# A change to a kernel

A Trainium2 kernel in Tile. Each change is traced through the code before it is run; then its result is given, and at the end why.

## The inputs

From the reference program:

~~~python
D_MODEL = 1024
BATCH = 1
SEQ = 2048
DEPTH = 2
N_EVEN = (DEPTH + 1) // 2
N_ODD = DEPTH // 2
NSA_HEADS = 8
NSA_KV_HEADS = 2
NSA_GROUP = NSA_HEADS // NSA_KV_HEADS
NSA_HEAD_DIM = 64
NSA_WIDTH = NSA_HEADS * NSA_HEAD_DIM
NSA_KV_WIDTH = NSA_KV_HEADS * NSA_HEAD_DIM
CMP_BLOCK = 32
CMP_STRIDE = 16
SLC_BLOCK = 64
SLC_TOPK = 8
WINDOW = 512
Q_BLOCK = 128
FORCE_BONUS = 1e4
NEG_INF = -1e30
SGU_GROUPS = 8
SGU_GROUP_DIM = 64
SGU_WIDTH = SGU_GROUPS * SGU_GROUP_DIM
SGU_CHUNK = 128
CONV_WIDTH = D_MODEL
CONV_KERNEL = 31
RMS_EPS = 1e-6
LN_EPS = 1e-5
EVEN_SPLIT_SIZES = (NSA_WIDTH, NSA_KV_WIDTH, NSA_KV_WIDTH, NSA_KV_WIDTH, NSA_KV_WIDTH,
                    NSA_KV_WIDTH, NSA_KV_WIDTH, 3 * NSA_HEADS, NSA_WIDTH,
                    SGU_WIDTH, SGU_WIDTH, SGU_WIDTH)
EVEN_IN_WIDTH = sum(EVEN_SPLIT_SIZES)
EVEN_MIX_WIDTH = NSA_WIDTH + SGU_WIDTH
kernel_name = "nsa_sgu_conformer_hybrid"
_first_inputs = setup_inputs
_narrow_inputs = setup_inputs
~~~

The reference program's inputs, by name, type and shape:

~~~text
x: float32 [1, 2048, 1024]
norm_pre: float32 [2, 1024]
norm_post: float32 [2, 1024]
even_w_in: float32 [1, 1024, 3352]
even_cmp_k_pe: float32 [1, 32, 64]
even_cmp_k_w1: float32 [1, 2048, 64]
even_cmp_k_w2: float32 [1, 64, 64]
even_cmp_v_pe: float32 [1, 32, 64]
even_cmp_v_w1: float32 [1, 2048, 64]
even_cmp_v_w2: float32 [1, 64, 64]
even_sgu_ln_g: float32 [1, 512]
even_sgu_ln_b: float32 [1, 512]
even_sgu_w: float32 [1, 8, 128, 128]
even_sgu_b: float32 [1, 8, 128]
even_w_out: float32 [1, 1024, 1024]
odd_w_in: float32 [1, 1024, 3072]
odd_dw_w: float32 [1, 31, 1024]
odd_dw_b: float32 [1, 1024]
odd_ln_g: float32 [1, 1024]
odd_ln_b: float32 [1, 1024]
odd_w_out: float32 [1, 1024, 1024]
~~~

## The kernel

This version passes the check below. Parts that the changes do not touch are left out, as marked.

~~~python
from contextlib import ExitStack
import concourse.bass as bass
import concourse.tile as tile
from concourse import mybir
from concourse.masks import make_identity
from concourse._compat import with_exitstack
F32 = mybir.dt.float32
F32R = mybir.dt.float32r
I32 = mybir.dt.int32
BF16 = mybir.dt.bfloat16
AF = mybir.ActivationFunctionType
ALU = mybir.AluOpType
AX = mybir.AxisListType
PSUM = bass.MemoryType.PSUM
DRAM = bass.MemoryType.DRAM
P = 128
S = 2048
D = 1024
KT = D // P
NT = S // P
HALF = 1024
NEG = -1e30
LOWEST = -3e38
PICKED = 1e30
TAPS = 31
RMS_EPS = 1e-6
LN_EPS = 1e-5
# ... lines 28 to 33 stand in the diff
        cuts[-2] = cuts[-1] - (cuts[-1] - cuts[-3]) // 2
    return list(zip(cuts, cuts[1:]))
class Halves:
    def __init__(self, parts):
        self.parts = parts
    def __getitem__(self, i):
        p, k, *rest = i
        return self.parts[k // 4][(p, k % 4, *rest)]
def merge(a, na, b, nb):
    ia = ib = 0
    while a is not None or b is not None:
        if b is None or (a is not None and ia * nb <= ib * na):
            if next(a, merge) is merge:
                a = None
            ia += 1
        else:
            if next(b, merge) is merge:
                b = None
            ib += 1
class Trunk:
    def __init__(self, ctx, tc, args):
        self.tc, self.nc, self.a, self.ctx = tc, tc.nc, args, ctx
        self.n = 0
        self.turns = 0
    def name(self, s):
        self.n += 1
        return f"{s}_{self.n}"
    def pool(self, ctx, name, bufs=1, space=None, side=None):
        kw = {} if space is None else {"space": space}
        if space is not DRAM:
            kw["reuse_waits"] = "tile"
        if side:
            kw["side"] = side
        return ctx.enter_context(self.tc.tile_pool(name=name, bufs=bufs, **kw))
    def tile(self, pool, shape, dt, tag, bufs=None):
        kw = {} if bufs is None else {"bufs": bufs}
        return pool.tile(shape, dt, name=self.name(tag), tag=tag, **kw)
    def split(self, hi, lo, src, hi_eng, lo_eng):
        if hi_eng is self.nc.scalar:
            self.nc.scalar.copy(hi, src)
        else:
            hi_eng.tensor_copy(hi, src)
        lo_eng.tensor_tensor(lo, src, hi.bitcast(F32), ALU.subtract)
    def rstd(self, pool, out, mean_sq, eps):
        v = self.nc.vector
        shape = list(out.shape)
        x = self.tile(pool, shape, F32, "rs_x", 2)
        i = self.tile(pool, shape, I32, "rs_i", 2)
        t = self.tile(pool, shape, F32, "rs_t", 2)
        v.tensor_scalar(x, mean_sq, eps, None, ALU.add)
        v.tensor_scalar(i, x.bitcast(I32), 1, None, ALU.logical_shift_right)
        v.tensor_scalar(out.bitcast(I32), i, -1, 0x5F3759DF, ALU.mult, ALU.add)
        v.tensor_scalar(x, x, -0.5, None, ALU.mult)
        for _ in range(3):
            v.tensor_tensor(t, out, out, ALU.mult)
            v.tensor_tensor(t, t, x, ALU.mult)
            v.scalar_tensor_tensor(out, t, 1.5, out, ALU.add, ALU.mult)
    def load_w(self, pool, pieces):
        nc = self.nc
        n = sum(p.shape[1] for p in pieces)
        raw = self.tile(pool, [P, KT, n], F32, "wraw", 1)
        o = 0
        for p in pieces:
            w = p.shape[1]
            nc.sync.dma_start(raw[:, :, o:o + w], p.rearrange("(k p) n -> p k n", p=P))
            o += w
        hi = self.tile(pool, [P, KT, n], F32R, "whi")
        lo = self.tile(pool, [P, KT, n], F32R, "wlo")
        self.split(hi, lo, raw, nc.scalar, nc.gpsimd)
        return hi, lo
    def dense_T(self, w, c0, hs):
        nc = self.nc
        whi, wlo = w
        outs = []
        for hhi, hlo in hs:
            o = self.tile(self.ps, [P, 512], F32, "A")
            for k in range(KT):
                wk = slice(c0, c0 + P)
                nc.tensor.matmul(o, whi[:, k, wk], hhi[:, k], start=(k == 0), stop=False)
                nc.tensor.matmul(o, whi[:, k, wk], hlo[:, k], start=False, stop=False)
                nc.tensor.matmul(o, wlo[:, k, wk], hhi[:, k], start=False, stop=(k == KT - 1))
            outs.append(o)
        return outs
    def dense_N(self, out, h, t0, w, c0, n):
        nc = self.nc
        whi, wlo = w
        hhi, hlo = h
        for k in range(KT):
            nc.tensor.matmul(out, hhi[:, k, t0:t0 + P], whi[:, k, c0:c0 + n],
                             start=(k == 0), stop=False)
            nc.tensor.matmul(out, hhi[:, k, t0:t0 + P], wlo[:, k, c0:c0 + n],
                             start=False, stop=False)
            nc.tensor.matmul(out, hlo[:, k, t0:t0 + P], whi[:, k, c0:c0 + n],
                             start=False, stop=(k == KT - 1))
    def load_rows(self, pool, rows, tags=None, tag="xin", bufs=4, pair_bufs=1):
# ... lines 129 to 135 stand in the diff
                x = pair[:, j % 2]
            self.nc.sync.dma_start(x, r)
            xs.append(x)
        return xs
    def normed_T(self, pool, xs, g, bufs, tags=("hhi", "hlo")):
        nc = self.nc
        n = 2 * KT // len(tags)
        parts = [self.tile(pool, [P, n, 512], F32R, t, bufs) for t in tags]
        hhi, hlo = parts if len(tags) == 2 else (Halves(parts[0:2]), Halves(parts[2:4]))
        ss = self.tile(pool, [P, 4], F32, "nss", 2)
        rs = self.tile(pool, [P, 4], F32, "nrs", 2)
        for j, x in enumerate(xs):
            junk = self.tile(pool, [P, D], BF16, "junk")
            nc.scalar.activation(junk, x, AF.Square, scale=1.0 / 32, accum_out=ss[:, j:j + 1])
        self.rstd(pool, rs, ss, RMS_EPS)
        for j, x in enumerate(xs):
            nc.vector.tensor_scalar(x, x, rs[:, j:j + 1], None, ALU.mult)
        for k in range(KT):
            pt = self.tile(self.ps, [P, 512], F32, "T", 2)
            for j in range(4):
                nc.tensor.transpose(pt[:, P * j:P * j + P], xs[j][:, P * k:P * k + P], self.ident)
            nc.scalar.activation(hhi[:, k], pt, AF.Copy, scale=g[:, k:k + 1])
            nc.vector.scalar_tensor_tensor(hlo[:, k], pt, g[:, k:k + 1], hhi[:, k].bitcast(F32),
                                           ALU.mult, ALU.subtract)
        return hhi, hlo
    def setup(self):
        nc, a = self.nc, self.a
        c = self.c = self.pool(self.ctx, "const")
        dr = self.dr = self.pool(self.ctx, "spill", 1, DRAM)
        self.q_d = dr.tile([2, 512, S], F32, name="q_d", tag="q_d")
        self.ksw_d = dr.tile([2, 256, S], F32, name="ksw_d", tag="ksw_d")
        self.vsw_d = dr.tile([S, 4, P], F32, name="vsw_d", tag="vsw_d")
        self.kvc_d = dr.tile([256, S], F32, name="kvc_d", tag="kvc_d")
# ... lines 169 to 182 stand in the diff
            self.nc.sync.dma_start(self.gpre[:, l], self.a["norm_pre"][l].rearrange("(k p) -> p k", p=P))
    def setup_sgu(self, pool):
        nc, a = self.nc, self.a
        wn = self.tile(pool, [P, D], F32, "xin", 4).rearrange("p (g j) -> p g j", g=8)
        nc.sync.dma_start(wn, a["even_sgu_w"][0].rearrange("g i j -> i g j"))
        nc.gpsimd.affine_select(out=wn, in_=wn, pattern=[[0, 8], [-1, P]], compare_op=ALU.is_ge,
                                fill=0.0, base=0, channel_multiplier=1)
        self.sw_hi = pool.tile([P, 8, P], F32R, name="sw_hi", tag="sw_hi")
        self.sw_lo = pool.tile([P, 8, P], F32R, name="sw_lo", tag="sw_lo")
        for q in range(2):
            pt = self.tile(self.ps, [P, 512], F32, "T", 2)
            for g in range(4):
                nc.tensor.transpose(pt[:, P * g:P * g + P], wn[:, 4 * q + g], self.ident)
            v = lambda t: t[:, 4 * q:4 * q + 4].rearrange("p g i -> p (g i)")
            self.split(v(self.sw_hi), v(self.sw_lo), pt, nc.scalar, nc.vector)
        self.sb = pool.tile([P, 8], F32, name="sb", tag="sb")
        nc.sync.dma_start(self.sb, a["even_sgu_b"][0].rearrange("g i -> i g"))
        self.sg = pool.tile([P, 2, 512], F32, name="sg", tag="sg")
        nc.sync.dma_start(self.sg[:, 0], a["even_sgu_ln_g"][0:1].partition_broadcast(P) if False
                          else a["even_sgu_ln_g"][0:1, :].to_broadcast([P, 512]))
        nc.sync.dma_start(self.sg[:, 1], a["even_sgu_ln_b"][0:1, :].to_broadcast([P, 512]))
    def project(self, half):
        nc, a = self.nc, self.a
        W = a["even_w_in"][0]
        t0 = half * HALF
        hp = self.hp
        col = lambda c0, n: W[:, c0:c0 + n]
        rows = lambda s: [a["x"][0, r:r + P, :] for r in range(s, s + 512, P)]
        x0 = self.load_rows(hp, rows(t0))
        wv = [self.load_w(self.wp, [col(C_V, 256)])]
        x1 = self.load_rows(hp, rows(t0 + 512), ("vhi", "vlo"))
        if half == 0:
            self.load_gpre()
        hs = [self.normed_T(hp, x, self.gpre[:, 0], 2) for x in (x0, x1)]
        if half == 0:
            self.setup_sgu(hp)
        def plain_T(w, c0, dst):
            for c, o in enumerate(self.dense_T(w, c0, hs)):
                st = self.tile(hp, [P, 512], F32, "stage", 4)
                nc.scalar.copy(st, o)
                nc.sync.dma_start(dst[:, t0 + 512 * c:t0 + 512 * c + 512], st)
        def split_T(w, c0, dst, f, scale):
            for c, o in enumerate(self.dense_T(w, c0, hs)):
                hi = self.tile(hp, [P, 512], F32R, "sthi", 2)
                lo = self.tile(hp, [P, 512], F32R, "stlo", 2)
                s = slice(t0 + 512 * c, t0 + 512 * c + 512)
                nc.scalar.mul(hi, o, scale)
                nc.vector.scalar_tensor_tensor(lo, o, scale, hi.bitcast(F32), ALU.mult, ALU.subtract)
                nc.sync.dma_start(dst[0, f:f + P, s], hi.bitcast(F32))
                nc.sync.dma_start(dst[1, f:f + P, s], lo.bitcast(F32))
        gvs = [self.tile(hp, [P, 4, 512], F32, "gv", 2) for _ in range(2)]
        wv.append(self.load_w(self.wp, [col(C_V + 256, 256)]))
        for i, w in enumerate(wv):
            for t in range(8):
                o = self.tile(self.ps, [P, 512], F32, "A")
                self.dense_N(o[:, :256], hs[t // 4], P * (t % 4), w, 0, 256)
                nc.scalar.activation(gvs[t // 4][:, t % 4, 256 * i:256 * i + 256], o[:, :256],
                                     AF.Gelu_apprx_tanh)
        w = self.load_w(self.wp, [col(C_KC, 256)])
# ... lines 242 to 244 left out
        for c in range(2):
# ... lines 246 to 248 left out
            rs = self.tile(hp, [P, 4], F32, "brs", 2)
            for t in range(4):
                st = self.tile(hp, [P, 6], F32, "bst", 2)
                nc.vector.bn_stats(st, gvs[c][:, t])
                nc.vector.bn_aggr(mv[:, t], st)
            self.rstd(hp, rs, mv[:, :, 1], LN_EPS)
            for t in range(4):
                v = gvs[c][:, t]
                nc.vector.tensor_scalar(v, v, mv[:, t, 0:1], rs[:, t:t + 1], ALU.subtract, ALU.mult)
                nc.vector.tensor_tensor(v, v, self.sg[:, 0], ALU.mult)
                nc.vector.tensor_tensor(v, v, self.sg[:, 1], ALU.add)
                self.split(vhi[:, t], vlo[:, t], v, nc.scalar, nc.vector)
            halves.append((vhi, vlo))
            if c == 0:
                w = self.load_w(self.wp, [col(C_KS, P), col(C_KW, P)])
                for ty in range(2):
                    split_T(w, P * ty, self.ksw_d, P * ty, 1.0)
            for g in range(8):
                o = self.tile(self.ps, [P, 512], F32, "A")
                for n, (wt, vt) in enumerate(((self.sw_hi, vhi), (self.sw_hi, vlo), (self.sw_lo, vhi))):
                    nc.tensor.matmul(o[:, :256], wt[:, g], vt[:, :, 64 * g:64 * g + 64],
                                     start=(n == 0), stop=(n == 2))
                nc.vector.tensor_scalar(gvs[c][:, :, 64 * g:64 * g + 64],
                                        o[:, :256].rearrange("p (n d) -> p n d", d=64),
                                        self.sb[:, g:g + 1], 0.5, ALU.add, ALU.mult)
        w = self.load_w(self.wp, [col(C_VS, P), col(C_VW, P + 24)])
        for t in range(8):
            o = self.tile(self.ps, [P, 512], F32, "A")
            self.dense_N(o[:, :280], hs[t // 4], P * (t % 4), w, 0, 280)
            kt = half * 8 + t
            st = self.tile(hp, [P, 4, P], F32R, "vstage", 2)
            self.split(st[:, :, 0:64], st[:, :, 64:128], o[:, :256].rearrange("p (y d) -> p y d", d=64),
                       nc.scalar, nc.vector)
            nc.sync.dma_start(self.vsw_d[P * kt:P * kt + P], st.bitcast(F32))
            nc.scalar.activation(self.gates[:, kt], o[:, 256:280], AF.Tanh, scale=0.5)
            nc.vector.tensor_scalar(self.gates[:, kt], self.gates[:, kt], 1.0, 0.25, ALU.add, ALU.mult)
        comp = self.compress(hp) if half == 1 else iter(())
        next(comp, None)
        for i in range(2):
            w = self.load_w(self.wp, [col(C_Q + 256 * i, 256)])
            for j in range(2):
                f = 256 * i + P * j
                split_T(w, P * j, self.q_d, f, 0.125)
                next(comp, None)
        for i in range(4):
            if i % 2 == 0:
                wu = self.load_w(self.wp, [col(C_U + P * i, 256)])
                wz = self.load_w(self.wp, [col(C_ZB + P * i, 256)])
            gu = []
            for c, o in enumerate(self.dense_T(wu, P * (i % 2), hs)):
                st = self.tile(hp, [P, 512], F32, "stage", 4)
                nc.scalar.activation(st, o, AF.Gelu_apprx_tanh)
                gu.append(st)
            for c, o in enumerate(self.dense_T(wz, P * (i % 2), hs)):
                st = gu[c]
                th = self.tile(hp, [P, 512], F32, "th", 2)
                nc.scalar.activation(th, o, AF.Tanh, scale=0.5)
                nc.vector.scalar_tensor_tensor(th, th, 1.0, o, ALU.add, ALU.mult)
                nc.vector.tensor_tensor(st, st, th, ALU.mult)
                pt = self.tile(self.ps, [P, 512], F32, "T", 2)
                for j in range(4):
                    nc.tensor.transpose(pt[:, P * j:P * j + P],
                                        gvs[c][:, j, P * i:P * i + P], self.ident)
# ... lines 312 to 317 left out
        for i in range(2):
            w = self.load_w(self.wp, [col(C_ZA + 256 * i, 256)])
            for j in range(2):
                f = 256 * i + P * j
                for c, o in enumerate(self.dense_T(w, P * j, hs)):
                    st = self.tile(hp, [P, 512], F32, "stage", 4)
                    th = self.tile(hp, [P, 512], F32, "th", 2)
# ... lines 325 to 328 left out
    def compress(self, pool):
# ... lines 330 to 334 left out
        for ty, nm in enumerate(("k", "v")):
            w2 = self.tile(pool, [P, P], F32, "w2")
# ... lines 337 to 343 left out
            src = self.tile(pool, [P, S], F32, "vhi")
            nc.sync.dma_start(src, self.kvc_d[P * ty:P * ty + P, :])
            w1d = a[f"even_cmp_{nm}_w1"][0].rearrange("(l d) e -> d l e", d=64)
            for l in range(0, 32, 8):
                raw, bhi, blo = part(F32), part(F32R), part(F32R)
# ... lines 349 to 371 left out
            h = self.tile(pool, [P, P], F32, "hs")
            th = self.tile(pool, [P, P], F32, "cth")
# ... lines 374 to 378 left out
            o1 = self.tile(self.ps, [P, 512], F32, "A")
            nc.tensor.transpose(o1[:, :P], h, self.ident)
            hs = self.tile(pool, [P, P], F32, "cth")
            nc.scalar.copy(hs, o1[:, :P])
            o2 = self.tile(self.ps, [P, 512], F32, "A")
# ... lines 384 to 396 left out
    def attention_consts(self, c):
# ... lines 398 to 400 left out
        nc.gpsimd.affine_select(out=self.winm[:, :P], in_=self.winm[:, :P], pattern=[[1, P]],
                                compare_op=ALU.is_gt, fill=NEG, base=0, channel_multiplier=-1)
        nc.gpsimd.affine_select(out=self.winm[:, 512:], in_=self.winm[:, 512:], pattern=[[-1, P]],
                                compare_op=ALU.is_ge, fill=NEG, base=0, channel_multiplier=1)
        self.cmpm = c.tile([P, 248], F32, name="cmpm", tag="cmpm")
        nc.gpsimd.memset(self.cmpm, 0.0)
        nc.gpsimd.affine_select(out=self.cmpm, in_=self.cmpm, pattern=[[-16, 248]],
                                compare_op=ALU.is_ge, fill=NEG, base=16 * 120 - 31,
                                channel_multiplier=1)
        self.rowok = c.tile([P, 1], F32, name="rowok", tag="rowok")
        nc.gpsimd.memset(self.rowok, 1.0)
        nc.gpsimd.affine_select(out=self.rowok, in_=self.rowok, pattern=[[0, 1]],
                                compare_op=ALU.is_ge, fill=0.0, base=-31, channel_multiplier=1)
        self.bonus = c.tile([P, NT, 32], F32, name="bonus", tag="bonus")
        nc.gpsimd.memset(self.bonus, 0.0)
        for u in range(2):
            r = slice(64 * u, 64 * u + 64)
            nc.gpsimd.affine_select(out=self.bonus[r], in_=self.bonus[r], pattern=[[2, NT], [-1, 32]],
                                    compare_op=ALU.is_ge, fill=NEG, base=u, channel_multiplier=0)
            flat = self.bonus[r].rearrange("p t j -> p (t j)")
# ... lines 421 to 423 left out
    def load_q(self, qt):
        nc, ap = self.nc, self.ap_
        hi = self.tile(ap, [P, 8, P], F32R, "qhi", 3)
        lo = self.tile(ap, [P, 4, P], F32R, "qlo", 3)
        src = self.q_d[:, :, P * qt:P * qt + P].rearrange("y (h d) t -> y d h t", d=64)
# ... lines 429 to 433 left out
    def load_kv(self, c):
        nc = self.nc
        s = slice(512 * c, 512 * c + 512)
        src = self.ksw_d[:, :, s].rearrange("x (y g d) t -> x g d y t", g=2, d=64)
# ... lines 438 to 443 left out
    def scores(self, out, q, g, r, K, ks):
        nc = self.nc
        hi, lo = q
        rows = slice(64 * g, 64 * g + 64)
# ... lines 448 to 452 left out
    def stage_c(self, qt, g, q):
# ... lines 454 to 457 left out
        o = self.tile(self.ps, [P, 4, P], F32, "A", 3)
# ... lines 459 to 471 left out
        if qt >= 4:
            pad = self.tile(ap, [P, 132], F32, "pad", 2)
            tmp = self.tile(ap, [P, P], F32, "ctmp", 2)
            imp = self.tile(ap, [P, 32], F32, "imp", 2)
            half = self.tile(ap, [P, 33], F32, "half", 2)
# ... lines 477 to 479 left out
            acc = pad[:, 1:129]
# ... lines 481 to 498 left out
    def stage_s(self, qt, g, pair, q, bm, out):
# ... lines 500 to 510 left out
        for r in range(2):
            h = 2 * pair + r
            n = end - w0
            for i, (s, e) in enumerate(pieces(w0, end)):
                o = self.tile(self.ps, [P, 512], F32, "A", 3)
                self.scores(o[:, :e - s], q, g, h, self.K[:, 1], slice(s, e))
                m0 = 640 - n + s - w0
# ... lines 518 to 522 left out
                o = self.tile(self.ps, [P, 512], F32, "A", 3)
# ... lines 524 to 550 left out
    def stage_v(self, qt, g, pair, Pc, Ps, Pw):
# ... lines 552 to 559 left out
        def turn(i):
# ... lines 561 to 567 left out
            hi = self.tile(ap, [P, 512], F32R, "pth", 5)
            lo = self.tile(ap, [P, 512], F32R, "ptl", 5)
# ... lines 570 to 572 left out
            else:
                raw = self.tile(ap, [P, 512], F32, "ptr", 2)
# ... lines 575 to 580 left out
        for i in range(0, len(items) + LAG, 2):
# ... lines 582 to 584 left out
            if i >= 0:
                hi, lo = ready.pop(i)
# ... lines 587 to 604 left out
    def attention(self):
# ... lines 606 to 609 left out
        def front(i):
# ... lines 611 to 613 left out
            if p == 0:
                if g == 0:
                    while loaded[0] <= qt // 4:
# ... lines 617 to 623 left out
        for i, (qt, g, p) in enumerate(units):
            if p == 0:
                front(i + 4)
            if i == len(units) - EARLY:
                early = self.wout_early()
            if i >= len(units) - EARLY:
                next(early, None)
# ... lines 631 to 633 left out
            if prev is None:
                for _ in s:
                    pass
# ... lines 637 to 641 left out
        for _ in self.stage_v(*prev):
            pass
    def wout_pieces(self, W, raws, places, which, w, lo):
        nc = self.nc
        w = w if w else {}
        for i in which:
            n, h = divmod(i, 2)
            w[n, h] = [self.tile(pool, [P, 4, 512], F32R, tag) for pool, tag in places[i]]
            pool, tag, *bufs = raws[i]
            raw = self.tile(pool, [P, 4, 512], F32, tag, *bufs)
            nc.sync.dma_start(raw, W[512 * h:512 * h + 512, 512 * n:512 * n + 512]
                              .rearrange("(k p) n -> p k n", p=P))
            self.split(*w[n, h], raw, nc.scalar, lo)
        return w
    def wout_early(self):
        nc = self.nc
        self.w1 = {(0, h): [self.tile(self.w1p, [P, 4, 512], F32R, f"w{h}{p}") for p in "hl"] for h in range(2)}
        for k in range(KT):
            hi, lo = (t[:, k % 4] for t in self.w1[0, k // 4])
            raw = self.tile(self.ap_, [P, 512], F32, "ptr", 2)
            nc.sync.dma_start(raw, self.a["even_w_out"][0][P * k:P * k + P, 0:512])
            self.split(hi, lo, raw, nc.scalar, nc.gpsimd)
            yield
    def out_project(self, lhs, w, gpost, scale, resid, write):
        nc, pool = self.nc, self.lp
        hhi, hlo = lhs
        ys = []
        for n in range(2):
            y = self.tile(self.ps, [P, 512], F32, "A")
            for k in range(KT):
                wh, wl = (part[:, k % 4] for part in w[n, k // 4])
                nc.tensor.matmul(y, hhi[:, k], wh, start=(k == 0), stop=False)
                nc.tensor.matmul(y, hhi[:, k], wl, start=False, stop=False)
                nc.tensor.matmul(y, hlo[:, k], wh, start=False, stop=(k == KT - 1))
            ys.append(y)
            yield
        x = self.tile(pool, [P, D], F32, "x", 5)
        nc.sync.dma_start(x, resid)
        ss = self.tile(pool, [P, 2], F32, "oss", 2)
        rs = self.tile(pool, [P, 1], F32, "ors", 2)
        junk = self.tile(pool, [P, D], BF16, "junk")
        t = self.tile(pool, [P, D], F32, "yn")
        for n, y in enumerate(ys):
            nc.scalar.activation(junk[:, 512 * n:512 * n + 512], y, AF.Square, scale=scale / 32,
                                 accum_out=ss[:, n:n + 1])
        nc.vector.tensor_tensor(ss[:, 0:1], ss[:, 0:1], ss[:, 1:2], ALU.add)
        self.rstd(pool, rs, ss[:, 0:1], RMS_EPS)
        for n, y in enumerate(ys):
            c = slice(512 * n, 512 * n + 512)
            nc.vector.scalar_tensor_tensor(t[:, c], y, rs, gpost[:, c], ALU.mult, ALU.mult)
        nc.gpsimd.tensor_tensor(x, x, t, ALU.add)
        nc.sync.dma_start(write, x)
        yield x
    def load_gpost(self, l, scale):
        g = self.tile(self.lp, [P, D], F32, "gpost")
        self.nc.sync.dma_start(g, self.a["norm_post"][l:l + 1, :].to_broadcast([P, D]))
        if scale != 1.0:
            self.nc.vector.tensor_scalar(g, g, scale, None, ALU.mult)
# ... lines 700 to 702 left out
    def out1(self, inner):
        nc, a, lp = self.nc, self.a, self.lp
        order = [5, 7, 6, 4, 1, 3, 2, 0, *range(8, NT)]
        slots = ("wraw", "whiA", "wloA")
        raws = {}
        def load(n):
# ... lines 709 to 711 left out
            raw = raws[n] = self.tile(lp, [P, 12, P], F32, slots[(n + 2) % 3])
            nc.sync.dma_start(raw[:, 0:8], self.ab_d[:, s:s + P].rearrange("(k p) t -> p k t", p=P))
            nc.sync.dma_start(raw[:, 8:12], self.za_d[:, s:s + P].rearrange("(k p) t -> p k t", p=P))
        load(0)
        load(1)
        w = self.wout_pieces(a["even_w_out"][0], [(lp, f"h{i}") for i in range(4, 8)],
                             [[(inner, f"w{i}h"), (inner, f"w{i}l")] for i in range(4)], (2, 3), self.w1, nc.gpsimd)
        for store in self.stores:
            store()
        gpost = self.load_gpost(0, 1.0)
        hs, xs = {}, []
        for n, i in enumerate(order):
            s = P * i
            load(n + 2)
            raw = raws.pop(n)
            nc.vector.tensor_tensor(raw[:, 0:4], raw[:, 0:4], raw[:, 8:12], ALU.mult)
            lhs = [self.tile(lp, [P, KT, P], F32R, "b4", 5) for _ in range(2)]
            self.split(*lhs, raw[:, 0:8], nc.scalar, nc.vector)
            done = n in (4, 8)
            if done:
                first, norm, xs = min(i for i, _ in xs), [x for _, x in sorted(xs, key=lambda e: e[0])], []
            *_, x = self.out_project(lhs, w, gpost, 1.0, a["x"][0, s:s + P, :], self.x1_d[s:s + P, :])
            xs.append((i, x))
# ... lines 735 to 747 stand in the diff
            o = 0
            for p in pieces:
                w = p.shape[1]
                nc.sync.dma_start(raw[:, :, o:o + w], p.rearrange("(k p) n -> p k n", p=P))
                o += w
            where, tag = ((pool, "A"), (inner, "B"))[i % 2]
            hi = self.tile(where, [P, KT, 256], F32R, "whi" + tag)
            lo = self.tile(where, [P, KT, 256], F32R, "wlo" + tag)
            self.split(hi, lo, raw, nc.scalar, nc.gpsimd)
# ... lines 757 to 770 stand in the diff
                zw[k] = load([W[:, 2 * D + P * k:2 * D + P * k + 256]])
        def zgate(k):
# ... lines 773 to 868 stand in the diff
        for i, nm in enumerate(("odd_ln_g", "odd_ln_b")):
            nc.sync.dma_start(cv[:, i], a[nm][0].rearrange("(k p) -> p k", p=P))
        self.hcv = self.tile(pool, [P, 2, KT], F32, "hcv")
# ... lines 872 to 896 stand in the diff
        def mean(s):
            o = self.tile(self.ps, [P, 512], F32, "T", 2)
            nc.tensor.matmul(o[:, :256], self.mean1, s[:, 0], start=True, stop=True)
            return o[:, :256]
        for q in range(2):
            load(Y[q], self.yc_d, q)
        yield
        s = b4()
        v.tensor_tensor(s, Y[0], Y[1], ALU.add)
        fold(s)
        m = mean(s)
        yield
        sq = []
        for y in Y:
            v.tensor_tensor(y, y, wide(m), ALU.subtract)
            sq.append(b4())
            nc.scalar.activation(sq[-1], y, AF.Square)
        nc.gpsimd.tensor_tensor(sq[0], sq[0], sq[1], ALU.add)
        yield
# ... lines 916 to 922 stand in the diff
        yield
        if c < 2:
            zs = [b4(), b4()]
        else:
            z = self.tile(pool, [P, 8, 256], F32, f"h{6 + c % 2}")
            zs = [z[:, 0:4], z[:, 4:8]]
        for q in range(2):
            load(zs[q], self.z_d, q)
        ts = []
        for q, y in enumerate(Y):
            v.tensor_tensor(y, y, wide(rs), ALU.mult)
            for i in range(4):
                k = 4 * q + i
                nc.scalar.activation(y[:, i], y[:, i], AF.Identity, scale=self.hcv[:, 0, k:k + 1],
                                     bias=self.hcv[:, 1, k:k + 1])
            ts.append(b4())
            nc.scalar.activation(ts[q], y, AF.Tanh)
        yield
        for y, t, z in zip(Y, ts, zs):
            v.scalar_tensor_tensor(y, t, 1.0, y, ALU.add, ALU.mult)
            nc.gpsimd.tensor_tensor(y, y, z, ALU.mult)
        yield
        hi, lo = (self.tile(pool, [P, KT, 256], F32R, f"h{2 * (c % 2) + i}") for i in range(2))
        for q, y in enumerate(Y):
            s = slice(4 * q, 4 * q + 4)
            self.split(hi[:, s], lo[:, s], y, nc.scalar, nc.gpsimd)
# ... lines 949 to 1012 stand in the diff
        c = self.pool(mid, "mid")
        self.Kc = c.tile([P, 2, P], F32R, name="Kc", tag="Kc")
        self.Vc = c.tile([P, 2, P], F32R, name="Vc", tag="Vc")
        self.gates = c.tile([P, NT, 24], F32, name="gates", tag="gates")
        with ExitStack() as ctx:
            self.ps = self.pool(ctx, "ps1", 4, PSUM)
            self.hp = self.pool(ctx, "hp")
            self.wp = self.pool(ctx, "wp", 2)
            for half in range(2):
                self.project(half)
        w1 = self.ctx.enter_context(ExitStack())
        self.w1p = self.pool(w1, "w1", side="right")
        with ExitStack() as ctx:
            kv = self.pool(ctx, "kv")
            self.V = {c: kv.tile([P, 4, 4, P], F32R, name=f"V{c}", tag=f"V{c}") for c in (3, 2, 1, 0)}
            self.K = kv.tile([P, 2, 2, S], F32R, name="K", tag="K")
            with ExitStack() as c1:
                self.ps = self.pool(c1, "psa", 4, PSUM)
                self.ap_ = self.pool(c1, "attn")
                self.attention_consts(self.ap_)
                self.attention()
        mid.close()
        self.tail(w1)
_INS = ["x", "norm_pre", "norm_post", "even_w_in", "even_cmp_k_pe", "even_cmp_k_w1", "even_cmp_k_w2",
        "even_cmp_v_pe", "even_cmp_v_w1", "even_cmp_v_w2", "even_sgu_ln_g", "even_sgu_ln_b",
        "even_sgu_w", "even_sgu_b", "even_w_out", "odd_w_in", "odd_dw_w", "odd_dw_b", "odd_ln_g",
        "odd_ln_b", "odd_w_out"]
@with_exitstack
def trunk_kernel(ctx: ExitStack, tc: tile.TileContext, args):
    Trunk(ctx, tc, args).run()
def kernel(**inputs):
    import numpy as np
# ... lines 1045 to 1048 left out
    for name in _INS:
        v = np.ascontiguousarray(inputs[name])
        arrays[f"in_{name}_dram"] = v
        args[name] = nc.dram_tensor(f"in_{name}_dram", v.shape, mybir.dt.from_np(v.dtype),
                                    kind="ExternalInput").ap()
    args["out"] = nc.dram_tensor("out_0_dram", (1, S, D), F32, kind="ExternalOutput").ap()
# ... lines 1055 to 1058 left out
~~~

## The check

Each version is built for the chip and then run in the instruction-level simulator with its race detector on. The run must end, and the outputs must be finite and agree with the reference within bounds. A version can fail by a data race, a semaphore race, a deadlock, NaN or inf, wrong values, a read of memory that it has not written, or a refusal by the build. The simulator fills memory that was never written with NaN and refuses most reads of bytes that still belong to an earlier tile. Tile gives a tile its slot at its first write; tiles of one tag take their slots in the order in which the code first writes them, while other ready work may be reordered; a deadlock over slots is found when the kernel is built.

## Change 1, to the kernel above

~~~diff
--- before.py
+++ after.py
@@ -28,6 +28,8 @@
 C_Q, C_KC, C_VC, C_KS, C_VS, C_KW, C_VW, C_G, C_ZA, C_U, C_V, C_ZB = (
     0, 512, 640, 768, 896, 1024, 1152, 1280, 1304, 1816, 2328, 2840)
 EARLY = 12
+PACE = 3.6, 1.8
+ON_POOL = (1, 4, 6), (1, 4)
 def pieces(a, b):
     cuts = [*range(a, b, 512), b]
     if len(cuts) > 2 and cuts[-1] - cuts[-2] < 256:
@@ -129,7 +131,7 @@
         xs = []
         for j, r in enumerate(rows):
             if tags is None:
-                x = self.tile(pool, [P, D], F32, tag, bufs)
+                x = self.tile(pool, [P, D + 32] if tag == "y" else [P, D], F32, tag, bufs)[:, :D]
             else:
                 if j % 2 == 0:
                     pair = self.tile(pool, [P, 2, D], F32, tags[j // 2], pair_bufs)
@@ -169,14 +171,12 @@
         self.za_d = dr.tile([512, S], F32, name="za_d", tag="za_d")
         self.ab_d = dr.tile([D, S], F32, name="ab_d", tag="ab_d")
         self.x1_d = dr.tile([S, D], F32, name="x1_d", tag="x1_d")
-        self.y_d = dr.tile([D, 8, 256], F32, name="y_d", tag="y_d")
-        self.yc_d = dr.tile([D, 8, 256], F32, name="yc_d", tag="yc_d")
-        self.z_d = dr.tile([D, 8, 256], F32, name="z_d", tag="z_d")
-        self.dwr_d = dr.tile([D, 47], F32, name="dwr_d", tag="dwr_d")
-        self.same = c.tile([P, 16], F32, name="same", tag="same")
+        self.yc_d = dr.tile([D, S], F32, name="yc_d", tag="yc_d")
+        self.z_d = dr.tile([D, S], F32, name="z_d", tag="z_d")
+        self.taps = c.tile([P, KT, TAPS], F32, name="taps", tag="taps")
+        self.cb = c.tile([P, KT], F32, name="cb", tag="cb")
         self.ident = c.tile([P, P], F32, name="ident", tag="ident")
         make_identity(nc, self.ident)
-        nc.vector.tensor_reduce(self.same, self.ident.rearrange("q (j c) -> q c j", c=16), AX.X, ALU.add)
         self.gpre = c.tile([P, 2, KT], F32, name="gpre", tag="gpre")
     def load_gpre(self):
         for l in range(2):
@@ -735,13 +735,10 @@
             if done:
                 hs[first // 4] = self.normed_T(lp, norm, self.gpre[:, 1], 1, self.chunk_tags(first // 4))
         return [hs[0], hs[1]]
-    def layer1_in(self, inner, half, hs, conv=None):
+    def layer1_in(self, inner, half, hs, early):
         nc, a, pool = self.nc, self.a, self.lp
         W = a["odd_w_in"][0]
-        m0 = half * P
-        by_phase = lambda t, c: t[:, :, 64 * c:64 * c + 64].rearrange("q p m -> q m p")
-        flat = lambda t: t.rearrange("q (m p) -> q m p", p=8)
-        self.piece = getattr(self, "piece", 0)
+        t0 = half * HALF
         def load(pieces):
             i, self.piece = self.piece, self.piece + 1
             raw = self.tile(pool, [P, KT, 256], F32, "wraw")
@@ -757,14 +754,28 @@
             return hi, lo
         def gated(k):
             w = load([W[:, i * D + P * k:i * D + P * k + P] for i in range(2)])
-            yt = self.tile(pool, [P, 8, P], F32, "b4", 5)
+            if half and k >= 6:
+                y = self.tile(self.late_conv, [P, HALF + 32], F32, "y", 2)
+            else:
+                y = self.tile(early, [P, HALF + 32], F32, "y", 5)
+            if half:
+                nc.scalar.copy(y[:, 0:32], self.hist[:, k])
+            else:
+                nc.gpsimd.memset(y[:, 0:32], 0.0)
             th = self.tile(pool, [P, 2, 512], F32, "b4", 5)
-            for c, o in enumerate(self.dense_T(w, P, hs)):
+            for c in range(2):
+                o, = self.dense_T(w, P, hs[c:c + 1])
                 nc.scalar.activation(th[:, c], o, AF.Tanh, scale=0.5)
-            for c, o in enumerate(self.dense_T(w, 0, hs)):
-                nc.vector.scalar_tensor_tensor(by_phase(yt, c), flat(th[:, c]), 1.0, flat(o),
+                self.beat()
+            for c in range(2):
+                o, = self.dense_T(w, 0, hs[c:c + 1])
+                nc.vector.scalar_tensor_tensor(y[:, 32 + 512 * c:544 + 512 * c], th[:, c], 1.0, o,
                                                ALU.add, ALU.mult)
-            nc.sync.dma_start(self.y_d[P * k:P * k + P, :, m0:m0 + P], yt)
+                self.beat()
+            if not half:
+                nc.scalar.copy(self.hist[:, k], y[:, HALF:])
+            e = "p" if k in ON_POOL[half] else "v"
+            self.work[e].append(self.conv(k, half, y, early, e))
         zw = {}
         def zload(k):
             if k < KT and k not in zw:
@@ -773,96 +784,78 @@
             zload(k)
             zload(k + 2)
             w = zw.pop(k)
-            st = [self.tile(pool, [P, 8, P], F32, "b4", 5) for _ in range(2)]
+            st = [self.tile(pool, [P, 2, 512], F32, "b4", 5) for _ in range(2)]
             for c in range(2):
                 th = self.tile(pool, [P, 2, 512], F32, "b4", 5)
                 for j in range(2):
                     o, = self.dense_T(w, P * j, hs[c:c + 1])
                     nc.scalar.activation(th[:, j], o, AF.Tanh, scale=0.5)
-                    nc.vector.scalar_tensor_tensor(by_phase(st[j], c), flat(th[:, j]), 1.0, flat(o),
-                                                   ALU.add, ALU.mult)
+                    nc.vector.scalar_tensor_tensor(st[j][:, c], th[:, j], 1.0, o, ALU.add, ALU.mult)
+                    self.beat()
                     yield
             for j in range(2):
-                nc.sync.dma_start(self.z_d[P * (k + j):P * (k + j) + P, :, m0:m0 + P], st[j])
+                nc.sync.dma_start(self.z_d[P * (k + j):P * (k + j) + P, t0:t0 + HALF],
+                                  st[j].rearrange("p c t -> p (c t)"))
         for k in range(KT):
             gated(k)
-            if conv and k:
-                conv(k - 1)
+        yield
         for k in range(0, KT, 2):
             yield from zgate(k)
     def load_hs(self, conv):
         rows = lambda s: [self.x1_d[r:r + P, :] for r in range(s, s + 512, P)]
         xs = (self.load_rows(self.lp, rows(HALF), tag="x", bufs=5),
-              self.load_rows(conv, rows(HALF + 512), ("yraw", "yraw"), pair_bufs=2))
+              [x[:, :D] for x in self.load_rows(conv, rows(HALF + 512), tag="y", bufs=5)])
         return [self.normed_T(self.lp, x, self.gpre[:, 1], 1, self.chunk_tags(c)) for c, x in enumerate(xs)]
     def conv_setup(self, c):
         nc, a = self.nc, self.a
-        nq = 47
+        nc.sync.dma_start(self.cb, a["odd_dw_b"][0].rearrange("(k p) -> p k", p=P))
         dwn = self.tile(c, [P, D], F32, "xin", 4)[:TAPS]
         nc.sync.dma_start(dwn, a["odd_dw_w"][0])
-        rev = self.tile(c, [TAPS, nq], F32, "rev")
-        nc.gpsimd.memset(rev, 0.0)
-        nc.gpsimd.affine_select(out=rev, in_=rev, pattern=[[1, nq]], compare_op=ALU.not_equal,
-                                fill=1.0, base=-37, channel_multiplier=1)
-        dwr = self.tile(c, [P, KT, nq], F32, "dwr")
+        o = self.tile(self.ps, [P, 512], F32, "A")
         for k in range(KT):
-            o = self.tile(self.ps, [P, 512], F32, "A")
-            nc.tensor.matmul(o[:, :nq], dwn[:, P * k:P * k + P], rev, start=True, stop=True)
-            nc.scalar.mul(dwr[:, k], o[:, :nq], 0.5)
-        nc.sync.dma_start(self.dwr_d.rearrange("(k p) q -> p k q", p=P), dwr)
-    def conv_bias(self, pool, tmp):
+            nc.tensor.matmul(o[:, 32 * k:32 * k + TAPS], dwn[:, P * k:P * k + P], self.ident[:TAPS, :TAPS],
+                             start=True, stop=True)
+        for k in range(KT):
+            nc.scalar.mul(self.taps[:, k], o[:, 32 * k:32 * k + TAPS], 0.5)
+    def conv(self, k, half, y, pool, eng):
         nc = self.nc
-        b = self.tile(tmp, [P, KT], F32, "cb_in")
-        nc.sync.dma_start(b, self.a["odd_dw_b"][0].rearrange("(k p) -> p k", p=P))
-        out = self.tile(pool, [P, 8, KT], F32, "cb")
-        o = self.tile(self.ps, [P, 512], F32, "A")
-        for g in range(8):
-            sel = self.tile(tmp, [P, 8, 16], F32, "cb_sel", 2)
-            nc.vector.tensor_copy(sel, self.ident[:, None, 16 * g:16 * g + 16].to_broadcast([P, 8, 16]))
-            nc.tensor.matmul(o[:, 8 * g:8 * g + 8], sel.rearrange("q p c -> q (p c)"), b, start=True, stop=True)
-        nc.scalar.copy(out.rearrange("q g k -> q (g k)"), o[:, :64])
-        self.cb = out
-    def conv(self, pool, k):
-        nc = self.nc
-        nq = 47
-        wt = self.tile(pool, [P, 8, 40], F32, "wt")
-        for p in range(8):
-            nc.sync.dma_start(wt[16 * p:16 * p + 16], self.dwr_d[P * k:P * k + P, 7 - p:nq - p]
-                              .rearrange("(g c) q -> c g q", c=16))
-        wh = self.tile(pool, [P, 8, 40], F32R, "wh", 2)
-        wl = self.tile(pool, [P, 8, 40], F32R, "wl", 2)
-        self.split(wh, wl, wt, nc.vector, nc.vector)
-        cols = lambda t, g: t[:, g].bitcast(F32)[:, :, None].to_broadcast([P, 40, 16])
-        chan = self.same[:, None, :].to_broadcast([P, 40, 16])
-        shape = lambda t: t.rearrange("q j (x c) -> q (j x) c", c=16)
-        by_row = lambda d, p: d[P * k:P * k + P, p, :].rearrange("(g c) m -> c g m", c=16)
-        raw = self.tile(pool, [P, 8, 260], F32, "yraw", 2)
-        nc.gpsimd.memset(raw[:, :, 0:4], 0.0)
-        for p in range(8):
-            nc.sync.dma_start(raw[16 * p:16 * p + 16, :, 4:], by_row(self.y_d, p))
-        hi = self.tile(pool, [P, 8, 260], F32R, "yhi")
-        lo = self.tile(pool, [P, 8, 260], F32R, "ylo")
-        for g2 in range(0, 8, 2):
-            s2 = slice(g2, g2 + 2)
-            self.split(hi[:, s2], lo[:, s2], raw[:, s2], nc.scalar, nc.vector)
-            o = self.tile(self.ps, [P, 2, 256], F32, "A")
-            for i in range(2):
-                g = g2 + i
-                ch = self.tile(pool, [P, 5, P], F32R, "ch", 2)
-                cl = self.tile(pool, [P, 5, P], F32R, "cl", 2)
-                nc.vector.tensor_tensor(shape(ch), cols(wh, g), chan, ALU.mult)
-                nc.vector.tensor_tensor(shape(cl), cols(wl, g), chan, ALU.mult)
-                n = 0
-                for j in range(5):
-                    s = slice(4 - j, 260 - j)
-                    for w, y in ((ch, hi), (ch, lo), (cl, hi)):
-                        nc.tensor.matmul(o[:, i], w[:, j], y[:, g, s], start=(n == 0), stop=(n == 14))
-                        n += 1
-            for i in range(2):
-                g = g2 + i
-                nc.scalar.activation(raw[:, g, 4:], o[:, i], AF.Identity, bias=self.cb[:, g, k:k + 1])
-        for p in range(8):
-            nc.sync.dma_start(by_row(self.yc_d, p), raw[16 * p:16 * p + 16, :, 4:])
+        win = lambda j: y[:, 2 + j:2 + j + HALF]
+        w = lambda j: self.taps[:, k, j:j + 1]
+        b = self.cb[:, k:k + 1]
+        if eng == "v":
+            acc = self.tile(self.ps, [P, HALF], F32, "acc", 1)
+            nc.vector.tensor_scalar(acc, win(0), w(0), b, ALU.mult, ALU.add)
+            yield
+            for j in range(1, TAPS):
+                out = acc
+                if j == TAPS - 1:
+                    out = self.tile(self.late_conv, [P, HALF], F32, "cout", 1)
+                nc.vector.scalar_tensor_tensor(out, win(j), w(j), acc, ALU.mult, ALU.add)
+                if j < TAPS - 1:
+                    yield
+        else:
+            out = self.tile(pool, [P, HALF], F32, "cacc", 1)
+            nc.scalar.activation(out, win(0), AF.Identity, scale=w(0), bias=b)
+            for j in range(1, TAPS):
+                t = self.tile(pool, [P, HALF], F32, "prod", 2)
+                nc.scalar.activation(t, win(j), AF.Copy, scale=w(j))
+                nc.gpsimd.tensor_tensor(out, out, t, ALU.add)
+                if j < TAPS - 1:
+                    yield
+        nc.sync.dma_start(self.yc_d[P * k:P * k + P, HALF * half:HALF * half + HALF], out)
+        yield
+    def pump(self, nv, np):
+        for e, n in (("v", nv), ("p", np)):
+            q = self.work[e]
+            while n > 0 and q:
+                if next(q[0], self) is self:
+                    q.pop(0)
+                else:
+                    n -= 1
+    def beat(self):
+        self.beats += 1
+        nv, np = (int(r * self.beats) - int(r * (self.beats - 1)) for r in PACE)
+        self.pump(nv, np)
     def layer1_consts(self):
         nc, a, pool = self.nc, self.a, self.lp
         cv = self.tile(pool, [P, 2, KT], F32, "cv")
@@ -872,25 +865,20 @@
         nc.vector.tensor_scalar(self.hcv, cv, 0.5, None, ALU.mult)
         self.mean1 = self.tile(pool, [P, P], F32, "mean1")
         nc.gpsimd.memset(self.mean1, 1.0 / D)
-    def chunk2(self, d, c, q):
-        h, p = c // 4, 2 * (c % 4)
-        return d[512 * q:512 * q + 512, p:p + 2, P * h:P * h + P].rearrange("(k c) p m -> c k p m", c=P)
     def gated_norm(self, c, slots, hand):
         nc, pool = self.nc, self.lp
         v = nc.vector
         b4 = lambda: self.tile(pool, [P, 4, 256], F32, "b4", 5)
         wide = lambda t: t[:, None, :].to_broadcast([P, 4, 256])
-        if c < 2:
-            Y = [self.tile(pool, [P, 4, 256], F32, "x", 5) for _ in range(2)]
+        if c < 3:
+            Y = [self.tile(pool, [P, 4, 256], F32, "x", 5),
+                 self.tile(*((self.late_conv, [P, 4, 256], F32, "Y", 1) if c == 2 else (pool, [P, 4, 256], F32, "x", 5)))]
         else:
             y = self.tile(slots[0], [P, 8, 256], F32, slots[1])
             Y = [y[:, 0:4], y[:, 4:8]]
-        h, p = c // 4, 2 * (c % 4)
         def load(dst, src, q):
-            for i in range(4):
-                r = P * (4 * q + i)
-                nc.sync.dma_start(dst[:, i].rearrange("c (p m) -> c p m", p=2),
-                                  src[r:r + P, p:p + 2, P * h:P * h + P])
+            nc.sync.dma_start(dst, src[512 * q:512 * q + 512, 256 * c:256 * c + 256]
+                              .rearrange("(i c) t -> c i t", c=P))
         def fold(s):
             v.tensor_tensor(s[:, 0:2], s[:, 0:2], s[:, 2:4], ALU.add)
             v.tensor_tensor(s[:, 0], s[:, 0], s[:, 1], ALU.add)
@@ -916,7 +904,7 @@
         fold(sq[0])
         var = mean(sq[0])
         yield
-        rs = self.tile(self.w2, [P, 256], F32, "lrs", 2)
+        rs = self.tile(self.w2, [P, 256], F32, "lrs", 1)
         v.tensor_scalar(rs, var, LN_EPS, None, ALU.add)
         v.reciprocal(rs, rs)
         nc.scalar.sqrt(rs, rs)
@@ -949,64 +937,68 @@
         hand[c] = hi, lo
         yield
     def out2(self, c, i, lhs, w, gpost):
-        rows = lambda d: d.rearrange("(m p) d -> p m d", p=8)
-        h, p = c // 4, 2 * (c % 4) + i
-        tok = lambda d: rows(d)[p, P * h:P * h + P, :]
+        s = 256 * c + P * i
+        tok = lambda d: d[s:s + P, :]
         ts = slice(P * i, P * i + P)
         return self.out_project([t[:, :, ts] for t in lhs], w, gpost, 0.5, tok(self.x1_d), tok(self.a["out"][0]))
     def tail(self, w1):
         with ExitStack() as ctx:
-            self.ps = self.pool(ctx, "ps2", 6, PSUM)
+            self.ps = self.pool(ctx, "ps2", 4, PSUM)
             lp = self.lp = self.pool(ctx, "late")
             with ExitStack() as c1:
                 hs = self.out1(self.pool(c1, "o1", side="right"))
             w1.close()
             inner = self.pool(ctx, "l1", side="right")
             self.layer1_consts()
-            with ExitStack() as c2:
-                self.conv_bias(lp, self.pool(c2, "cbs", side="right"))
-            for _ in self.layer1_in(inner, 0, hs):
-                pass
+            self.work, self.beats, self.piece = {"v": [], "p": []}, 0, 0
+            cl = self.late_conv = self.pool(ctx, "conv_l", side="right")
+            self.hist = cl.tile([P, KT, 32], F32, name="hist", tag="hist")
             c2 = ctx.enter_context(ExitStack())
             cp = self.pool(c2, "conv", side="right")
-            z = self.layer1_in(inner, 1, self.load_hs(cp), lambda k: self.conv(cp, k))
+            for _ in self.layer1_in(inner, 0, hs, cp):
+                pass
+            z = self.layer1_in(inner, 1, self.load_hs(cp), cp)
             step = lambda g, n=1: [next(g, None) for _ in range(n)]
-            step(z, 2)
-            self.conv(cp, KT - 1)
+            step(z, 3)
+            while self.work["p"]:
+                self.pump(1, 1)
             c2.close()
             wp = self.w2 = self.pool(ctx, "w2", side="right")
             n = 8
             hand = {}
-            own = [None] * 2 + [(lp, "wraw"), (inner, "whiB"), (inner, "wloB"), (lp, "h4"), (lp, "h5"), (lp, "wraw")]
+            own = [None] * 3 + [(lp, "h4"), (lp, "h5"), (lp, "wraw"), (lp, "h4"), (lp, "h5")]
             ln = [self.gated_norm(c, own[c], hand) for c in range(n)]
-            places = [[(wp, f"w{i}h"), (wp, f"w{i}l")] for i in range(3)] + [[(lp, "whiA"), (lp, "wloA")]]
+            places = [[(wp, f"w{i}h"), (wp, f"w{i}l")] for i in range(2)] + [[(inner, "whiB"), (inner, "wloB")], [(lp, "whiA"), (lp, "wloA")]]
             zs = lambda: step(z)
             l = lambda c: c < n and step(ln[c])
             step(z, 4)
             l(0), zs(), l(0), zs(), l(0), l(1), l(1), zs()
             wout = lambda which, w=None: self.wout_pieces(self.a["odd_w_out"][0], [(lp, "wraw")] * 4, places, which, w, self.nc.vector)
-            w = wout(range(3))
+            w = wout(range(2))
             l(0), l(1), zs(), l(0), l(1), zs(), l(0), l(1), zs(), l(0), l(1), zs()
-            wout([3], w)
+            wout([2], w)
             gpost = self.load_gpost(1, 0.5)
             l(2), zs(), l(1), zs(), l(2), zs(), zs()
+            wout([3], w)
             l(0), l(2), l(2), l(3), l(3), l(4)
             for c in range(n):
                 t = [self.out2(c, i, hand[c], w, gpost) for i in range(2)]
-                step(t[0])
+                beat = lambda: self.pump(3, 0)
+                step(t[0]), beat()
                 l(c + 2)
                 l(c + 1)
                 l(c + 3)
+                step(t[1]), beat()
+                l(c + 2)
+                if c:
+                    l(c + 4)
+                step(t[0]), beat()
                 step(t[0])
-                l(c + 2)
-                step(t[0])
-                step(t[1])
                 l(c + 3)
                 l(c + 2)
-                step(t[1])
+                step(t[1]), beat()
                 l(c + 4)
                 step(t[1])
-                l(c + 5)
     def run(self):
         self.setup()
         mid = self.ctx.enter_context(ExitStack())
~~~

### Trace

1. Hunks in order.
- Constants: `PACE = 3.6, 1.8`, `ON_POOL = (1,4,6),(1,4)`.
- `load_rows`: tag "y" tiles become [P, 1056], sliced to 1024.
- `setup`: `yc_d`, `z_d` become [D, S]; `taps`, `cb` join the const pool; `y_d`, `dwr_d`, `same` go.
- `layer1_in`: `y` in `early` (bufs 5) or `late_conv` (bufs 2), `hist`, `beat()`, work queues; `z_d` is written in token order; one new `yield`.
- `load_hs`: the second chunk uses tag "y", bufs 5, of the conv pool.
- `conv_setup`: eight matmuls into one "A" bank, then `taps`.
- `conv`: vector path with PSUM "acc" [P,1024] (bufs 1) and "cout"; pool path with "cacc" and "prod"; `pump`, `beat`.
- `gated_norm`: `c < 3`, tag "Y", new load; "lrs" bufs 1.
- `out2`: token slices.
- `tail`: ps2 bufs 4, pools `conv_l` and `conv`, new `own`, `places`, step order.

2. PSUM. "A" 4 banks, "T" 2, "acc" 4 KiB = 2 banks: 8 of 8. Each "v" tap has one PSUM tensor input (`acc`) and an fp32 output. The Trainium skill, Advanced Engine Details and Errata, allows one instruction to read several banks on trn2. The GpSimd taps touch SBUF only.

3. `conv_setup`. Does `start=True` for k+1 damage k's columns? The Trainium skill, PSUM — Partial Sum Buffer, says it clears bits and not data, and each matmul here is a single group. Reads cover 32k..32k+30, exactly the written columns. Window: token t sits at column 32+t; tap j reads 2+j+t, token t+j−30; tap 30 ends at column 1055 of 1056. Old form: `rev` set q = 37−j; the causal alignment matches. The call of `conv_setup` is left out.

4. Work amounts. A "v" generator counts 31 steps: 1 yield, 29 yields, then the final yield. A "p" generator counts 30. Each `gated` gives 4 beats, all before its own append. Over beats b0+1..b1 the v budget is int(3.6·b1) − int(3.6·b0).

5. Half 0, v queue: k = 0,2,3,5,7 (155 steps); p queue: 1,4,6. v work exists from beat 5; after beat b the steps done are int(3.6b) − 14. Conv 0 is done at 31 steps: int(3.6b) ≥ 45, b = 13. Conv 2 was appended after beat 12, so no idling. Conv 2 ends at ≥76, b = 22 (79). Conv 3 at ≥107, b = 30. Conv 5 at ≥138, b = 39. Conv 7 at ≥169, b = 47 (169.2).
p from beat 9, offset int(14.4) = 14: conv 1 at ≥44, b = 25; conv 4 at ≥74, b = 42; conv 6 at ≥104, b = 58.
Half 0 holds 32 + 16 = 48 beats.

6. "y" slots in half 0, five slots. The first write is the memset at the start of `gated(k)`, after beat 4k.
- y5 (after beat 20): y0 is done, y1..y4 live, one slot free.
- y6 (after 24): y2 done at 22; live y1,y3,y4,y5, so y6 fits.
- y7 (after 28): y1 done at 25; live 3,4,5,6, fits.
Tile allocates from a free pool, so this closes with all releases emitted earlier. Under strict rotation y6 would follow y1, whose last tap is emitted at beat 25, after the memset; the scheduler delays an allocation until a slot is free and may reorder other ready work.

7. `load_hs` after beat 48. Conv 6 has done int(86.4) − 14 − 60 = 12 of 30 steps, so y6 is live. Four row tiles plus y6 make five, which fits exactly. `normed_T` releases the four rows before half 1's y0. The remaining taps of y6 need only "prod" and "cacc".

8. Half 1. `gated(k)` starts after beat 48+4k. The v queue was empty from 47; work resumes at beat 53, offset int(187.2) = 187. v: k = 0,2,3,5,6,7. Conv 0 ends at ≥218, b = 61; conv 2 at 249, b = 70; conv 3 at 280, b = 78; conv 5 at 311, by the beats alone b = 87.
p: old conv 6 ends at 58 (104 exactly); conv 1 (appended after 56) ends at 134, b = 75; conv 4 at 164, by the beats alone b = 92.
Slots: y4 (after 64): live 1,2,3; y5 (after 68): live 1,2,3,4, the fifth fits. y6, y7 use the two `late_conv` slots. `hist[:, k]` is written in half 0 for every k before its read.

9. Closing `cp`. `step(z, 3)` ends at beat 82: v done 295 − 187 = 108, conv 5 has 15 done and 16 left. p done 147 − 104 = 43, 17 left. The `while` loop pumps 17 steps plus one call to pop, so 18 v steps: conv 5 finishes before `c2.close()`, and conv 6 has 2 steps. Convs 6 and 7 use only `late_conv` and PSUM; 29 + 31 = 60 steps remain.

10. Reads of `yc_d` against the last convs. 14 z beats remain, 83..96: v budget 345 − 295 = 50. Conv 6 finishes; conv 7 has 10 left at loop entry. Its store fills rows 896..1023, columns 1024..2047, needed by chunks c ≥ 4. The first step of `ln[c]` runs `load(Y[q], self.yc_d, q)`. The line before the loop is `l(0), l(2), l(2), l(3), l(3), l(4)`: `l(4)` is the first step of `ln[4]`, loading rows 512..1023, columns 1024..1279, for q = 1.
Count of z steps before it: 4, then 3 in the next line, 4, then 4: 15 calls, of which 14 beat and the last ends the generator. So all 50 are spent, and no pump lies between. Recount: after beat 82 and the loop, v done 108 + 18 = 126; plus 50 = 176 of 6·31 = 186. Ten are missing. The store is emitted in the 31st step, reached by the fourth `beat()` of c = 0 (3,6,9,12), well after `l(4)`.

11. Tile derives dependencies from program order, so this load is traced ahead of the first write of those bytes: it gets no wait on the store, and the store waits for the load. Rows 896..1023, columns 1024..1279 of `yc_d` have no earlier writer. Inside c = 0 the first `l(c+4)` is skipped by `if c:`, and the last comes after the fourth beat, which suits a start of `ln[4]` there, but the retained `l(4)` before the loop starts it earlier. Is the first `next` possibly short of the load? The printed generator has no `yield` before the load. The read of unwritten DRAM follows on every schedule.

12. Remaining places. Each norm has 7 steps; `ln[0]` gets 2+... : three, four, and one more, so `hand[0]` is set before the loop. SBUF totals cannot be formed from the printed lines; "y" adds about 29 KiB while the old conv tiles go. `own[3]` on "h4" holds the hs tiles only until z ends, before `l(3)`.

13. Weighing. A build refusal for space or a slot deadlock would come first but is not shown. The certain fault is step 11: an ordered read of never-written `yc_d` bytes. The forecast is a flagged unwritten read; NaN spreading to tokens 1024..1279 is the second form.

Verdict before the run: it reads memory that it has not written, or goes out of bounds (chance of passing: 10 in 100).

### Result

The version produced NaN or inf.

~~~text
NonfiniteError: yc_d_67 has 32768 nan elements, 25%
~~~

## Trying a fix

Step 11 found this fault. In `yc_d_67`, 32768 elements are 128 rows by 256 columns, 25% of one 512 by 256 load: rows 896..1023 of chunk 4, untouched until the last conv's store. The repair tried here traces `l(4)` after the fourth `beat()` of c = 0, while keeping two steps of `ln[4]` by that pass's end.

~~~diff
--- before.py
+++ after.py
@@ -981,5 +981,5 @@
             l(2), zs(), l(1), zs(), l(2), zs(), zs()
             wout([3], w)
-            l(0), l(2), l(2), l(3), l(3), l(4)
+            l(0), l(2), l(2), l(3), l(3)
             for c in range(n):
                 t = [self.out2(c, i, hand[c], w, gpost) for i in range(2)]
@@ -998,4 +998,6 @@
                 l(c + 2)
                 step(t[1]), beat()
+                if not c:
+                    l(4)
                 l(c + 4)
                 step(t[1])
~~~

Ten vector steps remain at loop entry and four beats offer twelve, so the store of conv 7 is traced before the moved load, which then waits for it. The moved step writes only the `h5` tile, and `ln[4]` still has two steps after c = 0, hence all eight before its hand-over. The order of the `b4` tiles is unchanged. What stays open is a value or race fault after this point that the NaN hid. Chance of passing: 86 in 100.

The patched version passed the check.

The patched version passed (it was not run on a chip). The run confirms that tracing the first step of `ln[4]` after the fourth `beat()` of c = 0 suffices. It is a cure: the store is traced ahead of the load. It gives up the early start of chunk 4's load before the loop; the paced convolutions stay. Emptying `self.work["v"]` just ahead of the old `l(4)` would be another place.

## Why change 1 failed

The rule comes from the order of the code: a store traced after a load gives that load nothing to wait on. Before the change, `self.conv(cp, KT - 1)` was traced whole ahead of every step of `ln`, so each load followed its store.

A chip would be harmed: the load would fetch whatever those DRAM bytes held, into tokens 1024 to 1279 (not run).

The trace in hindsight. Steps 10 and 11 decided it. The fault showed as NaN in the loaded `yc_d`.

Step 12: "Each norm has 7 steps" is false; `gated_norm` has eight `yield`s, and `hand[c]` is set in the eighth step. The eight `l(0)` calls before the loop just reach it, so `hand[0]` is still set in time.

Step 2: "Each "v" tap has one PSUM tensor input" is false for tap 0, whose `tensor_scalar` reads `win(0)` in SBUF and only writes `acc`. No tap has more than one PSUM tensor input, so nothing turned on it.

Step 3 rested on the left-out `conv_setup` call, step 6 on scheduler behaviour. The first run shows that the build found no slot deadlock and no space refusal; the patched version passed as well.

To carry over. When a producer's instructions are emitted by a paced generator queue, count the steps pumped before each consumer's first load and check that the store to the spilled region is traced ahead of it; a load traced first gets no wait on that store.
